# A change to a kernel

A Trainium2 kernel in raw Bass. Each change is traced through the code before it is run; then its result is given, and at the end why.

## The inputs

From the reference program:

~~~python
D_MODEL = 1024
BATCH = 1
SEQ = 256
DEPTH = 2
HEAD_DIM = 64
ROPE_DIM = HEAD_DIM // 4
ROPE_THETA = 500000.0
Q_BLOCK = 128
LN_EPS = 1e-5
DIFF_HEADS = 4
NSA_HEADS = 8
NSA_KV_HEADS = 2
NSA_CMP_LEN = 32
NSA_CMP_STRIDE = 16
NSA_CMP_HIDDEN = 256
NSA_SEL_LEN = 64
NSA_TOPK = 8
NSA_WINDOW = 512
NSA_Q_BLOCK = 64
NSA_N_BRANCH = 3
NSA_BIG = 1e4
NEG = -1e30
FOX_HEADS = D_MODEL // HEAD_DIM
FOX_WIDTH = FOX_HEADS * HEAD_DIM
D_FF = 4 * D_MODEL
ALPHA = (2 * DEPTH) ** 0.25
BETA = (8 * DEPTH) ** -0.25
N_EVEN = (DEPTH + 1) // 2
N_ODD = DEPTH // 2
DIFF_QK = DIFF_HEADS * 2 * HEAD_DIM
DIFF_V = DIFF_HEADS * 2 * HEAD_DIM
NSA_Q = NSA_HEADS * HEAD_DIM
NSA_KV = NSA_KV_HEADS * HEAD_DIM
EVEN_SPLITS = (DIFF_QK, DIFF_QK, DIFF_V, NSA_Q, NSA_KV, NSA_KV, NSA_KV, NSA_KV, NSA_KV, NSA_KV, NSA_HEADS * NSA_N_BRANCH)
EVEN_COLS = sum(EVEN_SPLITS)
EVEN_MIX = DIFF_V + NSA_Q
ODD_SPLITS = (FOX_WIDTH, FOX_WIDTH, FOX_WIDTH, FOX_HEADS)
ODD_COLS = sum(ODD_SPLITS)
DEPTH_2 = 1
def setup_inputs(seed=0):
    out = dict(first_inputs(seed))
    for name, value in second_inputs(seed + 1).items():
        if name != "x":
            out[name + "_2"] = value
    return out
def setup_inputs(seed=0):
    import zlib
    import numpy as np
    out = dict(_drawn_inputs(seed))
    spreads = {}
    factors = {'diff_subln': 3.785,
     'nsa_pe': 3.171,
     'nsa_cmp_b1': 5.353,
     'norm1_g_2': 2.817,
     'attn_sink_2': 64.0}
    for name, (base, spread) in spreads.items():
        noise = np.random.default_rng([zlib.crc32(name.encode()), seed]).standard_normal(out[name].shape)
        drawn = base * np.exp(spread * noise) if base else spread * noise
        out[name] = __import__('jax').numpy.asarray(drawn.astype(out[name].dtype))
    for name, factor in factors.items():
        out[name] = (out[name] * factor).astype(out[name].dtype)
    return out
~~~

## The kernel

This version passes the check below. Parts that the changes do not touch are left out, as marked.

~~~python
from contextlib import ExitStack
import math
import numpy as np
import concourse.bass as bass
from concourse import mybir
F32 = mybir.dt.float32
ALU = mybir.AluOpType
ACT = mybir.ActivationFunctionType
AX = mybir.AxisListType.X
P = 128
D = 1024
T = 256
TT = T // P
KT = D // P
HD = 64
# ... lines 16 to 22 left out
NCMP = (T - 32) // 16 + 1
# ... lines 24 to 37 left out
FIRST = {}
_n = 0
for _name, _count in SECTIONS:
    FIRST[_name] = _n
# ... lines 42 to 52 left out
POSITIONS = {1: 6, 2: 10, 4: 32}
# ... lines 54 to 58 left out
def schedule():
    at, out, chunk = dict(POSITIONS), [], 0
# ... lines 61 to 96 left out
def attention_units():
# ... lines 98 to 104 left out
    for kind in ("slc", "win", "cmp"):
        for qt in range(TT):
            for h in range(8):
                units.append((kind, qt, h, NCMP if kind == "cmp" else P * (qt + 1), h * HD, HD, group))
            group += 1
    for qt in range(TT):
        for h0 in (0, 8):
            for h in range(8):
                units.append(("fox", qt, h0 + h, P * (qt + 1), h * HD, HD, group))
            group += 1
    for qt in range(TT):
        for h in range(8):
            units.append(("loc", qt, h, 2 * T, h * HD, HD, group))
        group += 1
    return units
UNITS = attention_units()
INSTANCES = {"a0": (0, 64), "a1": (64, 96), "a2": (96, 112)}
# ... lines 122 to 128 stand in the diff
    with ExitStack() as ctx:
        def sb(name, shape, dt=F32):
            return ctx.enter_context(nc.sbuf_tensor(name, shape, dt))
        def sem(name):
            return ctx.enter_context(nc.semaphore(name))
# ... lines 134 to 139 left out
        xT = sb("xT", [P, KT, T])
        qk = sb("qk_tiles", [P, 32, T])
# ... lines 142 to 150 left out
        gate3 = sb("gate3", [P, TT, 24])
        vcmp = sb("vcmp", [P, 2, HD])
# ... lines 153 to 157 left out
        ps = ctx.enter_context(nc.psum_tensor("ps", [P, 8, 512], F32))
        s_full = [sem(f"slot_full{i}") for i in range(RING)]
        s_used = sem("chunks_used")
# ... lines 161 to 178 left out
        s_turn = sem("turned_psum")
        s_xT = sem("xT_by_act")
        s_xTv = sem("xT_by_dve")
        s_gates = sem("gates_psum")
# ... lines 183 to 188 stand in the diff
        s_hidsb = sem("cmp_hidden_sbuf")
        s_cmp = sem("cmp_kv_psum")
        s_cmpsb = sem("cmp_kv_sbuf")
        s_crot = sem("cmp_rotated")
        s_ckey = sem("cmp_keys_ready")
# ... lines 194 to 250 left out
        s_pool = sem("pool_chain")
# ... lines 252 to 254 left out
        def C(name, p=P):
            a, w = CONST_AT[name]
            return con[0:p, a:a + w]
        def R(name, p=P):
            a, w = PARAM_AT[name]
            return par[0:p, a:a + w]
# ... lines 261 to 288 left out
        cmpin = qk[:, 24:28, :].rearrange("p a b -> p (a b)")[:, 0:2 * 16 * 2 * NCMP].rearrange(
            "p (j m g n) -> p j m g n", j=2, m=16, g=2)
        kcraw = qk[:, 28, 0:2 * NCMP]
        kcd = qk[:, 28, 32:32 + 2 * NCMP]
        hidT = qk[:, 29, 0:4 * 2 * NCMP].rearrange("p (j t n) -> p j t n", j=2, t=2)
        hrow = qk[:, 30, :]
        kctmp = qk[:, 28, 64:64 + 2 * NCMP]
        foxq = qk[0:66, 0:16, :]
        foxk = qk[0:66, 16:32, :]
        ctxr = qk[:, 24:32, :].rearrange("p a b -> p (a b)").rearrange("p (t f) -> p t f", t=2)
        cT = qk[:, 16:24, :]
        poolmat = y[:].rearrange("p t f -> p (t f)").rearrange("p (g t c) -> p g t c", g=4, t=2)
        dT = qk[:, 9:13, :]
        mod_slot = [v[:].rearrange("p t f -> p (t f)"), qk[:, 8:16, :].rearrange("p a b -> p (a b)"),
                    qk[:, 16:24, :].rearrange("p a b -> p (a b)"), mix[:].rearrange("p t f -> p (t f)")]
        mod_slot = [w.rearrange("p (k n) -> p k n", k=4) for w in mod_slot]
# ... lines 305 to 311 stand in the diff
                  Y_SLOT: y[:].rearrange("p t f -> p (t f)"), XT_SLOT: xT[:].rearrange("p k t -> p (k t)"),
                  PAR_SLOT: par[:, 0:SLOT]}
        moe_slot = lambda i: ring[:, i, :] if i < RING else others[i] if i in others else qslots[:, i - RING, :]
        def used(n):
            if BEFORE_LOOP <= n < BEFORE_LOOP + LOOPED:
                return s_late, n - BEFORE_LOOP + 1
            return s_used, RINGED + n + 1 - (LOOPED if n >= BEFORE_LOOP else 0)
        h2 = mix
        hg = masked[:, 0:2, :].rearrange("p a b -> p (a b)").rearrange("p (k c) -> p k c", k=KT)
# ... lines 321 to 355 left out
        def unit_operands(u):
# ... lines 357 to 359 left out
            half = slice(lo, lo + HD)
# ... lines 361 to 382 left out
        def _(sp):
# ... lines 384 to 389 left out
            with sp.Fori(1, RINGED // RING) as it:
                for s in range(RING):
                    sp.wait_ge(s_used, it * RING + (s - RING + 1))
                    sp.dma_start(ring[:, s, :], d_stream[bass.ds(it * RING + s, 1)].rearrange("o p c -> (o p) c")
                                 ).then_inc(s_full[s], 16)
            for n in range(RINGED // RING * RING, RINGED):
                sp.wait_ge(s_used, n - RING + 1)
# ... lines 397 to 405 left out
            for n_experts, at, chunk0 in SCHEDULE:
# ... lines 407 to 409 left out
                for c in range(3):
                    for a in range(n_experts):
# ... lines 412 to 415 left out
                        elif slot < RING:
                            sp.wait_ge(s_used, RINGED - RING + (slot - RINGED) % RING + 1)
# ... lines 418 to 421 left out
                        elif slot == XT_SLOT:
                            sp.wait_ge(s_used, FIRST["shared"] + 2)
                        elif slot == PAR_SLOT:
                            sp.wait_ge(s_chosen, TT)
                        else:
                            sp.wait_ge(s_odone, UNITS[-1][6] + 1)
# ... lines 428 to 442 left out
        def _(pe):
            def chunk(n, per=0, it=0):
                pe.wait_ge(s_full[n % RING], it * (16 * per) + 16 * (n // RING + 1) if per else 16 * (n // RING + 1))
                return ring[:, n % RING, :]
# ... lines 447 to 468 left out
            def panel(n0, started, jobs, k_per=4, between=None):
                width = SLOT // k_per
                for c in range(KT // k_per):
                    w = chunk(n0 + c).rearrange("p (k n) -> p k n", k=k_per)
                    for kind, src, col, n, bank, off in jobs:
                        for kk in range(k_per):
                            k = c * k_per + kk
                            if kind == "ws":
                                mm = pe.matmul(ps[0:n, bank, off:off + T], w[:, kk, col:col + n], src[:, k, :],
                                               start=bank not in started, stop=k == KT - 1, skip_group_check=True)
                                started.add(bank)
                            else:
                                t = kind
                                mm = pe.matmul(ps[:, bank, off:off + n], src[:, k, t * P:(t + 1) * P],
                                               w[:, kk, col:col + n], start=bank not in started, stop=k == KT - 1,
                                               skip_group_check=True)
                                started.add(bank)
                    mm.then_inc(s_used, 1)
                    if between and c == 0:
# ... lines 488 to 499 stand in the diff
                        for k in range(len(pair[0][1])):
                            for n, (lhs, keys) in enumerate(pair):
                                key, col = keys[k]
# ... lines 503 to 509 stand in the diff
                        nk = UNITS[u][3]
                        pe.wait_ge(s_exp, u + 1)
                        if u >= 2:
                            pe.wait_ge(s_pTsb, u - 1)
                        for t in range((nk + P - 1) // P):
                            n = min(P, nk - t * P)
                            mm = pe.transpose(ps[0:n, 2 + u % 2, t * P:(t + 1) * P], prob[:, u % 4, t * P:t * P + n], ident)
                        mm.then_inc(s_pT, 1)
                    u = i - 4
                    if a <= u < b:
                        _, _, _, vals = unit_operands(u)
                        _, _, _, nk, col, w, g = UNITS[u]
                        pe.wait_ge(s_pTsb, u + 1)
                        if u == group_units(g)[0] and g >= 2:
                            pe.wait_ge(s_odone, g - 1)
                        for t, val in enumerate(vals):
                            n = min(P, nk - t * P)
                            mm = pe.matmul(ps[:, 4 + g % 2, col:col + w], probT[0:n, u % 2, t * P:(t + 1) * P], val,
# ... lines 528 to 533 stand in the diff
                    mm = pe.matmul(ps[:, bank, at + m:at + m + 1], mod_sum[:, f:f + P], C("ones")[:, 0:1],
                                   start=True, stop=True)
                mm.then_inc(s_mps, 1)
            def mod_row(vector):
                for half in range(2):
                    f = vector * D + half * 512
                    mm = pe.matmul(ps[:, 2 * vector + half, :], C("ones"), mod_sum[:, f:f + 512], start=True, stop=True)
                mm.then_inc(s_mps, 1)
            def out_projection(n0, before_last=None):
                ws = [chunk(n0 + c).rearrange("p (k n) -> p k n", k=2) for c in range(4)]
                for q in range(4):
                    if q == 3 and before_last:
                        before_last()
                    t, half = q // 2, q % 2
                    for k in range(KT):
                        mm = pe.matmul(ps[:, q, :], xT[:, k, t * P:(t + 1) * P],
                                       ws[k // 2][:, k % 2, half * 512:(half + 1) * 512], start=k == 0, stop=k == KT - 1)
                        if q == 3 and k % 2 == 1:
                            mm.then_inc(s_used, 1)
                    if q < 3:
                        mm.then_inc(s_quarter, 1)
            def mlp(layer, hook=None):
                n0 = FIRST[f"mlp{layer}"]
                pe_done = layer * 2 * MLP_STEPS
                def step(it, last):
                    for j in range(2):
                        pe.wait_ge(s_relu, it * 2 + (pe_done + EARLY))
                        started = set()
                        for c in range(2):
                            w = chunk(n0 + 2 * j + c, 1, it).rearrange("p (k n) -> p k n", k=4)
                            for m in range(4):
                                bank = 4 + 2 * j + m // 2
                                for kk in range(4):
                                    k = 4 * c + kk
                                    mm = pe.matmul(ps[:, bank, (m % 2) * T:(m % 2 + 1) * T], w[:, kk, m * P:(m + 1) * P],
                                                   xT[:, k, :], start=bank not in started, stop=k == KT - 1,
                                                   skip_group_check=True)
                                    started.add(bank)
                            mm.then_inc(s_used, 1)
                    pe.wait_ge(s_acc, it + (layer * MLP_STEPS + EARLY))
                    ws = []
                    for q in range(4):
                        t, half = q // 2, q % 2
                        for k in range(8):
# ... lines 578 to 583 left out
                            if q == 3 and k % 2 == 1:
                                mm.then_inc(s_used, 1)
# ... lines 586 to 595 left out
            def ws4(bank, src=xT):
                return [("ws", src, m * P, P, bank + m // 2, (m % 2) * T) for m in range(4)]
            def rotate4(rot, s, dst=6):
                for m in range(2):
                    mm = rotate(rot, raw[:, s, 2 * m:2 * m + 2, :], dst + m, 512)
                mm.then_inc(s_rot, 1)
            panel(FIRST["kv_cmp"], set(), [("ws", xT, 0, P, 0, 0), ("ws", xT, P, P, 0, T), ("ws", xT, 2 * P, P, 1, 0),
                                           (0, xT, 3 * P, P, 1, T), (1, xT, 3 * P, P, 1, T + P)])
            panel(FIRST["qk_diff"], set(), ws4(2))
            pe.wait_ge(s_const, 32)
            pe.wait_ge(s_projsb, 1)
            panel(FIRST["qk_diff"] + 2, set(), ws4(0))
            pe.wait_ge(s_projsb, 2)
            rotate4(C("rot1"), 0)
            n0 = FIRST["cmp"]
            pe.wait_ge(s_blk, 4)
            for c in range(2):
                ws = [chunk(n0 + 2 * c + j).rearrange("p (m n) -> p m n", m=8) for j in range(2)]
                for mi in range(8):
                    m = 8 * c + mi
                    for j in range(2):
                        mm = pe.matmul(ps[j * HD:j * HD + 2 * NCMP, 4, 0:256], cmpin[:, j, m, :, :].rearrange("p g n -> p (g n)"),
# ... lines 618 to 623 stand in the diff
                    rows = slice(j * HD, j * HD + 2 * NCMP)
                    for nt in range(2):
# ... lines 626 to 667 stand in the diff
            turn(x, "ln0", warm=LN_WARM)
            wait_xT("ln0")
            mlp(0)
            def x_columns():
# ... lines 672 to 674 left out
            turn(x, "ln1", between=x_columns)
            wait_xT("ln1")
            n0 = FIRST["in_odd"]
            for j in range(4):
                if j == 1:
                    pe.wait_ge(s_msb, 1)
                if j >= 3:
                    pe.wait_ge(s_projsb, 6 + j - 2)
# ... lines 683 to 689 left out
            for j in range(4, 6):
                pe.wait_ge(s_projsb, 6 + j - 2)
                b = 2 * (j % 3)
                panel(n0 + 2 * j, set(), [(t, xT, 0, 512, b + t, 0) for t in range(TT)])
            pe.wait_ge(s_projsb, 12)
# ... lines 695 to 711 left out
            def keys_values(src, col, start):
                for k in range(KT):
                    pe.matmul(ps[:, 2, col:col + T], w[:, k, 0:P], src[:, k, :], start=start and k == 0, stop=k == KT - 1,
                              skip_group_check=True)
# ... lines 716 to 724 left out
            keys_values(xT, 0, False).then_inc(s_used, 1)
# ... lines 726 to 728 left out
            pe.wait_ge(s_projsb, 13)
            rotate(C("rot2"), raw[:, 1, 0, :], 4, T).then_inc(s_rot, 1)
            pe.wait_ge(s_roped, 5)
            panel(n0 + 2, set(), [(t, xT, 0, 512, 4 + t, 0) for t in range(TT)])
            pe.wait_ge(s_projsb, 14)
            rotate4(C("rot2"), 0)
            pe.wait_ge(s_projsb, 15)
# ... lines 736 to 743 left out
            pe.wait_ge(s_roped, 6)
# ... lines 745 to 767 left out
            def shared_up(c, t):
# ... lines 769 to 777 left out
                if t == 1:
                    mm.then_inc(s_used, 1)
# ... lines 780 to 841 left out
            mm.then_inc(s_used, 1)
# ... lines 843 to 849 left out
            def gate_up(n_experts, slots, counts):
                width = P // n_experts
                for c in range(2):
                    ws = []
# ... lines 854 to 857 left out
                    for kk in range(4):
                        k = 4 * c + kk
                        for a in range(n_experts):
                            cols = slice(a * width, (a + 1) * width)
                            mm = pe.matmul(ps[cols, 4, :], hg[:, k, cols], ws[a][:, kk, :], start=k == 0, stop=k == KT - 1,
                                           skip_group_check=True)
# ... lines 864 to 871 left out
            def down(n_experts, slots, buf, counts):
                width = P // n_experts
                ws = []
# ... lines 875 to 878 left out
                for k in range(2):
                    for half in range(2):
                        for a in range(n_experts):
                            mm = pe.matmul(ps[a * width:(a + 1) * width, 5 + half, :],
                                           probT[:, buf, k * P + a * width:k * P + (a + 1) * width],
                                           ws[a][:, k, half * 512:(half + 1) * 512], start=k == 0, stop=k == 1,
                                           skip_group_check=True)
# ... lines 886 to 955 left out
        def _(act):
            chain = [0]
            def link(ins):
                chain[0] += 1
                ins.then_inc(s_act, 1)
                act.wait_ge(s_act, chain[0])
            def panel_done(section, n):
                act.wait_ge(s_used, FIRST[section] + n)
            def take_turn(name, dst, tiles=KT):
                for t in range(TT):
                    act.wait_ge(s_turn, TURN_AT[name] + 2 * t + (1 if tiles == KT else 2))
# ... lines 967 to 974 left out
                    i.then_inc(s_xT, 1)
            def copy(dst, src, **kw):
                return act.activation(dst, src, ACT.Copy, **kw)
            def copy_panel(dst, bank):
# ... lines 979 to 985 stand in the diff
                        nk = UNITS[u][3]
                        act.wait_ge(s_mask, u + 1)
                        if u >= 4:
                            act.wait_ge(s_pT, u - 3)
                        act.activation(prob[:, u % 4, 0:nk], masked[:, u % 4, 0:nk], ACT.Exp, bias=negmax[:, u:u + 1],
                                       scale=-1.0, accum_out=esum[:, u:u + 1]).then_inc(s_exp, 1)
                    if a <= u - 5 < b and group_units(UNITS[u - 5][6])[-1] == u - 5:
                        kind, qt, _, _, _, _, g = UNITS[u - 5]
                        if kind == "loc":
                            act.wait_ge(s_sinkin, qt + 1)
                            act.activation(esink, sinksh, ACT.Exp).then_inc(s_esink, 1)
# ... lines 997 to 1002 stand in the diff
            def std(t=None):
                norms[0] += 1
                act.wait_ge(s_var, norms[0])
                cols = slice(0, TT) if t is None else slice(t, t + 1)
# ... lines 1007 to 1010 left out
            def mean_squares(ready, before, only=None):
                for t in range(TT) if only is None else (only,):
                    act.wait_ge(ready, before + t + 1)
# ... lines 1014 to 1016 left out
            take_turn("x0", xT)
            act.dma_start(con[:, P:], d_consts[:, P:]).then_inc(s_const, 16)
            act.wait_ge(s_const, 32)
            act.activation(csil[:].rearrange("p k c -> p (k c)"), R("cvec"), ACT.Silu).then_inc(s_csil, 1)
            act.wait_ge(s_lam, 1)
            act.activation(lexp, lsum, ACT.Exp).then_inc(s_lexp, 1)
            panel_done("kv_cmp", 2)
            for j in range(2):
                for g in range(2):
                    rows = slice(g * HD, (g + 1) * HD)
                    copy(XS(j)[0:HD, g, :], ps[rows, 0, j * T:(j + 1) * T])
                    i = copy(XS(j)[HD:P, g, 0:T - 1], ps[rows, 0, j * T + 1:(j + 1) * T])
            copy(kvraw[:, 0, :], ps[:, 1, 0:T])
            for t in range(TT):
                i = copy(v[:, t, 512:640], ps[:, 1, T + t * P:T + (t + 1) * P])
            i.then_inc(s_projsb, 1)
            panel_done("qk_diff", 2)
            copy_panel(raw[:, 0], 2).then_inc(s_projsb, 1)
            panel_done("qk_diff", 4)
            copy_panel(raw[:, 1], 0).then_inc(s_projsb, 1)
            panel_done("cmp", 4)
# ... lines 1038 to 1043 stand in the diff
                    i = act.activation(hidT[:, j, nt, :], ps[:, 4 + j, nt * 32:nt * 32 + 2 * NCMP],
                                       ACT.Gelu_apprx_tanh, bias=R("b1")[:, 2 * j + nt:2 * j + nt + 1])
            i.then_inc(s_hidsb, 1)
            panel_done("v_diff", 2)
# ... lines 1048 to 1064 stand in the diff
            take_turn("ln0", xT)
            def mlp(layer):
                with act.Fori(0, MLP_STEPS) as it:
                    for j in range(2):
                        base = layer * 2 * MLP_STEPS
                        act.wait_ge(s_used, it * 8 + (FIRST[f"mlp{layer}"] + 2 * j + 2))
# ... lines 1071 to 1076 left out
            take_turn("ln1", xT)
            for j in range(6):
                panel_done("in_odd", 2 * j + 2)
# ... lines 1080 to 1090 left out
                i.then_inc(s_projsb, 1)
# ... lines 1092 to 1110 left out
            for i in range(2):
                act.wait_ge(s_mps, 3 + i)
                copy(gaterow[:, 1 - i, :], ps[:, 2 * (1 - i):2 * (1 - i) + 2, :].rearrange("p a b -> p (a b)")).then_inc(s_msb, 1)
# ... lines 1114 to 1123 left out
            i.then_inc(s_projsb, 1)
            panel_done("in_2", 3)
            copy_panel(raw[:, 0], 0).then_inc(s_projsb, 1)
# ... lines 1127 to 1129 left out
            i.then_inc(s_projsb, 1)
            act.wait_ge(s_dps, 1)
            copy_panel(dT, 4).then_inc(s_dsb, 1)
            act.wait_ge(s_mps, 5)
            copy(modT[:, 16:32, 0], ps[:, 0, 0:16]).then_inc(s_msb, 1)
# ... lines 1135 to 1142 left out
            def gates(t, bank):
                act.wait_ge(s_rps, t + 1)
                act.activation(score[:, t, :], ps[:, bank, 0:NEXP], ACT.Sigmoid).then_inc(s_score, 1)
            def take_h2(t):
                for half in range(2):
                    act.wait_ge(s_h2, 2 * t + half + 1)
                    copy(h2[:, t, half * 512:(half + 1) * 512], ps[:, 2 * t + half, :]).then_inc(s_h2sb, 1)
# ... lines 1150 to 1161 left out
            copy(weightT, ps[E, 0, 0:256]).then_inc(s_wT, 1)
            def take_gathered(n, bank=5):
                act.wait_ge(s_gather, n)
                copy(hg[:, 0:4, :].rearrange("p k c -> p (k c)"), ps[:, bank, :]).then_inc(s_hga, 1)
            def block_silu(n, gate_up_used, down_used):
# ... lines 1167 to 1170 left out
                copy(yslot[:, 0:512], ps[:, 5, :]).then_inc(s_ya, 1)
# ... lines 1172 to 1186 left out
        def _(dve):
            chain = [0]
            def link(ins):
                chain[0] += 1
                ins.then_inc(s_dve, 1)
                dve.wait_ge(s_dve, chain[0])
# ... lines 1193 to 1205 left out
            def rope(out, src, banks, cos, sin, tiles, tmp=None):
                for m in range((tiles + 1) // 2):
                    n = min(2, tiles - 2 * m)
                    s3 = [P, n, T]
                    o, i0 = out[:, 2 * m:2 * m + n, :], src[:, 2 * m:2 * m + n, :]
                    rot = ps[:, banks + m, 0:n * T].rearrange("p (a c) -> p a c", a=n)
                    part = (probT[:, 0, 0:n * T] if tmp is None else tmp).rearrange("p (a c) -> p a c", a=n)
                    dve.tensor_tensor(o, i0, cos.unsqueeze(1).to_broadcast(s3), ALU.mult)
                    link(dve.tensor_tensor(part, rot, sin.unsqueeze(1).to_broadcast(s3), ALU.mult))
                    i = dve.tensor_tensor(o, o, part, ALU.add)
                    if 2 * m + n < tiles:
                        link(i)
                return i
# ... lines 1219 to 1224 left out
            def take_group(g):
# ... lines 1226 to 1230 left out
                if kind == "loc":
                    dve.tensor_tensor(sinksh, R("sink"), negmax[:, a:a + n], ALU.add).then_inc(s_sinkin, 1)
# ... lines 1233 to 1270 left out
            def norm_diff():
                def variance():
                    dve.tensor_scalar(drms, dms, 1.0 / P, LN_EPS, ALU.mult, ALU.add).then_inc(s_var, 1)
                def root():
                    dve.wait_ge(s_std, 1)
                    inv_sqrt(drs, drms, dstd, dnw)
                    link(dve.tensor_scalar(drs, drs, 1.0 - LAM_INIT, None, ALU.mult))
                def scale(t, gain):
                    dif = mix[:, t, 0:512].rearrange("p (h w) -> p h w", h=4)
                    by = R("subln").unsqueeze(1) if gain else drs[:, 4 * t:4 * t + 4].unsqueeze(2)
                    return lambda: link(dve.tensor_tensor(dif, dif, by.to_broadcast([P, 4, P]), ALU.mult))
                return {DIFF_NORM_AT: variance, DIFF_NORM_AT + 2: root} | {
                    DIFF_NORM_AT + 3 + 2 * t + gain: scale(t, gain) for t in range(TT) for gain in range(2)}
            def attention(name, hooks):
                a, b = INSTANCES[name]
                for i in range(a, b + 6):
                    if i < b:
                        kind, qt, h, nk, _, _, _ = UNITS[i]
                        _, _, mask, _ = unit_operands(i)
                        dve.wait_ge(s_sc, i + 1)
                        if i >= 4:
                            dve.wait_ge(s_exp, i - 3)
                        first = negsink[:, h:h + 1] if kind == "loc" else 1e38
                        dve.tensor_tensor_reduce(out=masked[:, i % 4, 0:nk], in0=scores(i)[:, 0:nk], in1=mask,
                                                 scale=-1.0 if kind == "fox" else -SCALE, scalar=first,
                                                 op0=ALU.add, op1=ALU.min, accum_out=negmax[:, i:i + 1]).then_inc(s_mask, 1)
                    u = i - 3
                    if a <= u < b:
                        nk = UNITS[u][3]
                        n = P if nk >= P else nk
                        w = P * ((nk + P - 1) // P)
                        dve.wait_ge(s_pT, u + 1)
                        dve.tensor_copy(probT[0:n, u % 2, 0:w], ps[0:n, 2 + u % 2, 0:w]).then_inc(s_pTsb, 1)
                    u = i - 5
                    if a <= u < b and u == group_units(UNITS[u][6])[-1]:
                        take_group(UNITS[u][6])
                    if i - a in hooks:
                        hooks[i - a]()
# ... lines 1309 to 1349 left out
            def residual(section, before, norm):
                for q in range(4):
# ... lines 1352 to 1354 left out
                    else:
                        dve.wait_ge(s_used, FIRST[section] + 4)
# ... lines 1357 to 1376 left out
            def mlp(layer, norm, hook=None):
# ... lines 1378 to 1381 left out
                def step(it, last):
# ... lines 1383 to 1389 left out
                    for q in range(4):
                        if q < 3:
                            dve.wait_ge(s_quarter, it * 3 + (3 * layer * (MLP_STEPS + 1) + 3 + q + 1))
                        else:
                            dve.wait_ge(s_used, it * 8 + (FIRST[f"mlp{layer}"] + 8))
                        half = y[:, q // 2, (q % 2) * 512:(q % 2 + 1) * 512]
# ... lines 1396 to 1427 left out
            link(dve.tensor_scalar(negsink[:], R("sink"), -1.0, None, ALU.mult))
# ... lines 1429 to 1431 left out
            dve.tensor_scalar(thresholds, C("iota1")[:, 0:UNIT_ROUNDS], float(UNIT), -float(UNIT), ALU.mult, ALU.add)
            dve.memset(kept[:], 3e30)
            dve.tensor_scalar(ecol, C("place1"), -1.0, None, ALU.add)
            dve.tensor_scalar(keymul, C("place1"), float(FIXED), float(NEXP), ALU.is_gt, ALU.mult)
            link(dve.tensor_scalar(keyadd, C("place1"), float(FIXED), 1e6, ALU.is_le, ALU.mult))
            link(dve.scalar_tensor_tensor(out=keyadd, in0=keyadd, scalar=float(NEXP), in1=C("place1"), op0=ALU.add,
                                          op1=ALU.subtract))
            dve.wait_ge(s_rot, 1)
            rope(qk[:, 0:4, :], raw[:, 0], 6, C("cos1"), C("sin1"), 4).then_inc(s_roped, 1)
# ... lines 1441 to 1476 stand in the diff
            normed()
            take_turn("ln0", xT)
            mlp(0, lambda t: layer_norm(t, vec[:, 1, :], vec[:, 3, :], s_vecB, 32))
            normed()
            take_turn("ln1", xT)
# ... lines 1482 to 1485 left out
            for c in range(2):
                i = dve.scalar_tensor_tensor(out=amod[:, 8 * c:8 * c + 8], in0=modT[:, 8:16, c], scalar=1.0, in1=R("norm1"),
# ... lines 1488 to 1525 left out
            dve.wait_ge(s_rot, 5)
# ... lines 1527 to 1530 left out
            i.then_inc(s_roped, 1)
            dve.wait_ge(s_rot, 6)
            dve.wait_ge(s_roped, 5)
            rope(qk[:, 0:4, :], raw[:, 0], 6, C("cos2"), C("sin2"), 4).then_inc(s_roped, 1)
# ... lines 1535 to 1541 left out
            for q in range(4):
# ... lines 1543 to 1545 left out
                else:
                    dve.wait_ge(s_used, FIRST["out_2"] + 4)
# ... lines 1548 to 1672 left out
            dve.tensor_scalar(perm, C("expert", NEXP), place, None, ALU.is_equal).then_inc(s_perm, 1)
# ... lines 1674 to 1712 left out
        def _(pool):
            def row(dst, src, s):
                pool.dma_start(dst, src.to_broadcast([P, D])).then_inc(s, 16)
            pool.wait_ge(s_const, 32)
            pool.wait_ge(s_projsb, 1)
            pe3 = R("pe").rearrange("p (j m) -> p j m", j=2)
            for j in range(2):
                for g in range(2):
                    pool.tensor_copy(cmpin[:, j, :, g, :], windows(XS(j), g)).then_inc(s_pool, 1)
                    pool.wait_ge(s_pool, 2 * j + g + 1)
                    pool.tensor_tensor(cmpin[:, j, :, g, :], cmpin[:, j, :, g, :],
                                       pe3[:, j, :].unsqueeze(2).to_broadcast([P, 16, NCMP]), ALU.add).then_inc(s_blk, 1)
# ... lines 1725 to 1734 left out
                               ).then_inc(s_ada[c], 16)
            def load_modulation_later(layer):
                per = MOD_CHUNKS[layer]
                with pool.Fori(1, MLP_STEPS) as it:
# ... lines 1739 to 1744 stand in the diff
                pool.dma_start(mod_slot[c], d_ada[c].rearrange("p (k n) -> p k n", k=4)).then_inc(s_ada[c], 16)
            pool.wait_ge(s_normed, 1)
            row(vec[:, 0, :], d_gain[1, 0:1, :], s_vecA)
            row(vec[:, 2, :], d_bias[1, 0:1, :], s_vecA)
# ... lines 1749 to 1755 left out
            pool.wait_ge(s_odone, UNITS[INSTANCES["a1"][1] - 1][6] + 1)
# ... lines 1757 to 1770 left out
def rope_tables(positions_and_freqs, rows):
    n = len(positions_and_freqs[0][0])
    cos, sin = np.ones((rows, n)), np.zeros((rows, n))
    for pos, inv, at in positions_and_freqs:
        ang = inv[:, None] * pos[None, :]
        for half in range(2):
# ... lines 1777 to 1779 left out
def rotation(pairs):
    rot = np.zeros((P, P))
    for at, half in pairs:
# ... lines 1783 to 1896 left out
~~~

## The check

Each version is built for the chip and then run in the instruction-level simulator with its race detector on. The run must end, and the outputs must be finite and agree with the reference within bounds. A version can fail by a data race, a semaphore race, a deadlock, NaN or inf, wrong values, a read of memory that it has not written, or a refusal by the build. The simulator fills memory that was never written with NaN and refuses most reads of bytes that still belong to an earlier tile. The race detector takes semaphore waits and drains, with what follows from them, as order. Queue order serves between TensorE's matmuls and transposes, except in the row-tile case below; on another engine it does not order a compute instruction's write after an earlier compute instruction's read, whatever the distance. It also counts as data races, when nothing orders them, two engines on one PSUM bank and 32-partition quadrant, reads included; two matmuls from different row tiles of one tiling mode into one bank and quadrant; and two Pool instructions in which different Q7 cores both read or both write the same 16 partitions, the cores being counted from each operand's start partition. A wait on an engine's compute instruction covers its earlier compute instructions. Most reads of SBUF or PSUM bytes last written under another tensor's name are refused, padding included.

## Change 1, to the kernel above

~~~diff
--- before.py
+++ after.py
@@ -122,7 +122,9 @@
 LN_WARM = (0, 3)
 START_WARM = 2
 DIFF_NORM_AT = 40
-ROPE_AT = 5
+KEYS_AT = 6
+KV_ROPE_AT = 8
+ROPE_AT = (13, 16)
 def group_units(g):
     return [u for u, unit in enumerate(UNITS) if unit[6] == g]
 def build(nc, d_stream, d_params, d_consts, d_pool, d_x, d_ctx, d_gain, d_bias, d_ada, d_bada, d_final, d_out):
@@ -183,6 +185,13 @@
         s_projsb = sem("proj_sbuf")
         s_rot = sem("rotated_psum")
         s_roped = sem("roped")
+        s_gate = sem("branch_gates")
+        s_qps = sem("first_queries_psum")
+        s_qhalf = sem("first_queries_sbuf")
+        s_rotb = sem("second_queries_rotated")
+        s_part = sem("query_sine_parts")
+        s_ropeb = sem("second_queries_roped")
+        s_kvroped = sem("keys_values_roped")
         s_blk = sem("cmp_blocks")
         s_hrow = sem("cmp_hidden_rows")
         s_hps = sem("cmp_hidden_psum")
@@ -305,7 +314,8 @@
         mod_sum = pairs[:].rearrange("p a b -> p (a b)")
         kvraw = qk[:, 18:20, :]
         raw2 = qk[:, 20:24, :]
-        ropetmp = qk[:, 24:26, :].rearrange("p a b -> p (a b)")
+        ropetmp = [qk[:, 24 + 2 * m:26 + 2 * m, :] for m in range(2)]
+        kvtmp = qk[:, 30:32, :].rearrange("p a b -> p (a b)")
         qslots = qk[:].rearrange("p a b -> p (a b)").rearrange("p (s c) -> p s c", c=SLOT)
         tables = CONST_AT["rot1"][0]
         others = {VEC_SLOT: vec[:, 2:4, :].rearrange("p a f -> p (a f)"), CON_SLOT: con[:, tables:tables + SLOT],
@@ -488,12 +498,17 @@
                         between()
             def rotate(rot, src, bank, n):
                 return pe.matmul(ps[:, bank, 0:n], rot, src, start=True, stop=True)
-            def attention(name):
+            def attention(name, pieces=None):
                 a, b = INSTANCES[name]
                 for i in range(a, b + 4):
                     if i < b and i % 2 == 0:
                         if UNITS[i][0] == "slc" and UNITS[i - 1][0] == "diff":
                             pe.wait_ge(s_roped, 4)
+                            pe.wait_ge(s_ckey, 2)
+                        if UNITS[i][0] == "slc" and UNITS[i - 3][0] == "diff":
+                            pe.wait_ge(s_part, 2)
+                        if UNITS[i][0] == "slc" and UNITS[i][2] == 4:
+                            pe.wait_ge(s_ropeb, 1)
                         if i >= 2:
                             pe.wait_ge(s_mask, i if UNITS[i][0] == "diff" or i < 18 else i - 2)
                         pair = [unit_operands(i + n)[:2] for n in range(2)]
@@ -503,7 +518,7 @@
                                 mm = pe.matmul(scores(i + n)[:, col:col + key.shape[1]], lhs, key, start=True, stop=True)
                                 if k == len(keys) - 1:
                                     mm.then_inc(s_sc, 1)
-                        if i < a + 4:
+                        if i < a + 4 and not pieces:
                             keep_warm(START_WARM, 4 + (UNITS[a][6] + 1) % 2)
                     u = i - 3
                     if a <= u < b:
@@ -528,6 +543,8 @@
                                            start=t == 0, stop=t == len(vals) - 1)
                         if u == group_units(g)[-1]:
                             mm.then_inc(s_o, 1)
+                    for piece in (pieces or {}).get(i - a, ()):
+                        piece()
             def mod_columns(first, tiles, bank, at=0):
                 for m in range(tiles):
                     f = first + m * P
@@ -618,6 +635,12 @@
                                        ws[j][:, mi, :], start=m == 0, stop=m == 15, skip_group_check=True)
                         if mi == 7:
                             mm.then_inc(s_used, 1)
+            pe.wait_ge(s_projsb, 3)
+            for t in range(TT):
+                for k in range(KT):
+                    mm = pe.matmul(ps[:, 1, t * 24:(t + 1) * 24], xT[:, k, t * P:(t + 1) * P],
+                                   R("wgate")[:, k * 24:(k + 1) * 24], start=k == 0, stop=k == KT - 1)
+            mm.then_inc(s_gates, 1)
             def turn_hidden():
                 pe.wait_ge(s_hrow, 1)
                 for j in range(2):
@@ -626,42 +649,70 @@
                         mm = pe.transpose(ps[:, 4 + j, nt * 32:nt * 32 + 2 * NCMP],
                                           hrow[rows, nt * P:(nt + 1) * P], ident[rows, rows])
                 mm.then_inc(s_hps, 1)
+                pe.wait_ge(s_roped, 1)
+                rotate4(C("rot1"), 1)
             panel(FIRST["v_diff"], set(), [(t, xT, 0, 512, 2 + t, 0) for t in range(TT)],
                   between=turn_hidden)
-            pe.wait_ge(s_roped, 1)
-            pe.wait_ge(s_projsb, 3)
-            rotate4(C("rot1"), 1)
-            pe.wait_ge(s_hidsb, 1)
-            for nt in range(2):
-                mm = pe.matmul(ps[:, 5, 0:2 * NCMP], R("w2k")[:, nt * P:(nt + 1) * P], hidT[:, 0, nt, :],
-                               start=nt == 0, stop=nt == 1)
-            for g in range(2):
+            def compressed():
+                pe.wait_ge(s_hidsb, 1)
                 for nt in range(2):
-                    mm = pe.matmul(ps[0:NCMP, 5, 64 + g * HD:64 + (g + 1) * HD], hidT[:, 1, nt, g * NCMP:(g + 1) * NCMP],
-                                   R("w2v")[:, nt * HD:(nt + 1) * HD], start=nt == 0, stop=nt == 1)
-            mm.then_inc(s_cmp, 1)
-            panel(FIRST["kv_win"], set(), [("ws", xT, 0, P, 0, 0), (0, xT, P, P, 0, T), (1, xT, P, P, 0, T + P)], 8)
-            pe.wait_ge(s_cmpsb, 1)
-            for t in range(TT):
+                    mm = pe.matmul(ps[:, 7, 0:2 * NCMP], R("w2k")[:, nt * P:(nt + 1) * P], hidT[:, 0, nt, :],
+                                   start=nt == 0, stop=nt == 1)
+                for g in range(2):
+                    for nt in range(2):
+                        mm = pe.matmul(ps[0:NCMP, 7, 64 + g * HD:64 + (g + 1) * HD], hidT[:, 1, nt, g * NCMP:(g + 1) * NCMP],
+                                       R("w2v")[:, nt * HD:(nt + 1) * HD], start=nt == 0, stop=nt == 1)
+                mm.then_inc(s_cmp, 1)
+            def window_keys(k0):
+                w = chunk(FIRST["kv_win"]).rearrange("p (k n) -> p k n", k=8)
+                for k in range(k0, k0 + 4):
+                    pe.matmul(ps[:, 6, 0:T], w[:, k, 0:P], xT[:, k, :], start=k == 0, stop=k == KT - 1, skip_group_check=True)
+            def window_values(t):
+                w = chunk(FIRST["kv_win"]).rearrange("p (k n) -> p k n", k=8)
                 for k in range(KT):
-                    mm = pe.matmul(ps[:, 5, 256 + t * 24:256 + (t + 1) * 24], xT[:, k, t * P:(t + 1) * P],
-                                   R("wgate")[:, k * 24:(k + 1) * 24], start=k == 0, stop=k == KT - 1)
-            mm.then_inc(s_gates, 1)
-            rotate(C("rot1"), kcraw, 4, 2 * NCMP).then_inc(s_crot, 1)
-            pe.wait_ge(s_projsb, 4)
-            started = set()
+                    mm = pe.matmul(ps[:, 6, T + t * P:T + (t + 1) * P], xT[:, k, t * P:(t + 1) * P], w[:, k, P:2 * P],
+                                   start=False, stop=k == KT - 1, skip_group_check=True)
+                if t == TT - 1:
+                    mm.then_inc(s_used, 1)
+            def rotate_compressed():
+                pe.wait_ge(s_cmpsb, 1)
+                rotate(C("rot1"), kcraw, 7, 2 * NCMP).then_inc(s_crot, 1)
             def rotate_kv():
                 pe.wait_ge(s_projsb, 5)
-                rotate(C("rot1"), kvraw, 1, 512).then_inc(s_rot, 1)
-            panel(FIRST["q_nsa"], started, ws4(2), between=rotate_kv)
-            pe.wait_ge(s_projsb, 6)
+                rotate(C("rot1"), kvraw, 6, 512).then_inc(s_rot, 1)
+            def queries(half, c, mm2):
+                if c == 0 and mm2 == 0:
+                    if half == 0:
+                        pe.wait_ge(s_ckey, 2)
+                    else:
+                        pe.wait_ge(s_kvroped, 1)
+                w = chunk(FIRST["q_nsa"] + c).rearrange("p (k n) -> p k n", k=4)
+                m = 2 * half + mm2
+                for kk in range(4):
+                    k = 4 * c + kk
+                    mm = pe.matmul(ps[:, 7 - half, mm2 * T:(mm2 + 1) * T], w[:, kk, m * P:(m + 1) * P], xT[:, k, :],
+                                   start=k == 0 and mm2 == 0, stop=k == KT - 1, skip_group_check=True)
+                if half == 0 and c == 1 and mm2 == 1:
+                    mm.then_inc(s_qps, 1)
+                if half == 1 and mm2 == 1:
+                    mm.then_inc(s_used, 1)
+            def rotate_queries(half):
+                if half == 0:
+                    pe.wait_ge(s_qhalf, 1)
+                else:
+                    pe.wait_ge(s_projsb, 6)
+                mm = rotate(C("rot1"), raw2[:, 2 * half:2 * half + 2, :], 7 - half, 512)
+                mm.then_inc(s_rotb if half else s_rot, 1)
+            pe.wait_ge(s_gate, 1)
             pe.wait_ge(s_roped, 2)
-            for m in range(2):
-                mm = rotate(C("rot1"), raw2[:, 2 * m:2 * m + 2, :], 6 + m, 512)
-            mm.then_inc(s_rot, 1)
-            pe.wait_ge(s_roped, 3)
-            pe.wait_ge(s_ckey, 2)
-            attention("a0")
+            attention("a0", {
+                0: [compressed, lambda: window_keys(0)], 1: [lambda: window_keys(4)], 2: [lambda: window_values(0),
+                                                                                         lambda: pe.wait_ge(s_projsb, 4)],
+                3: [lambda: window_values(1)], 4: [rotate_compressed], 5: [lambda: queries(0, 0, 0)],
+                6: [rotate_kv, lambda: queries(0, 0, 1)], 7: [lambda: queries(0, 1, 0)], 8: [lambda: queries(0, 1, 1)],
+                9: [lambda: queries(1, 0, 0)], 10: [lambda: queries(1, 0, 1)],
+                11: [lambda: rotate_queries(0), lambda: queries(1, 1, 0)], 12: [lambda: queries(1, 1, 1)],
+                14: [lambda: rotate_queries(1)]})
             turn(mix, "mix0")
             wait_xT("mix0")
             out_projection(FIRST["out_even"])
@@ -979,7 +1030,7 @@
                 for m in range(2):
                     i = copy(dst[:, 2 * m:2 * m + 2, :], ps[:, bank + m, :].rearrange("p (a c) -> p a c", a=2))
                 return i
-            def exps(name):
+            def exps(name, hooks=None):
                 a, b = INSTANCES[name]
                 for u in range(a, b + 6):
                     if u < b:
@@ -997,6 +1048,8 @@
                     if u == DIFF_NORM_AT:
                         act.wait_ge(s_var, 1)
                         act.activation(dstd, drms, ACT.Sqrt).then_inc(s_std, 1)
+                    if hooks and u - a in hooks:
+                        hooks[u - a]()
             def warm():
                 act.activation(warmed, C("ones")[:, 0:1], ACT.Sqrt)
             norms = [1]
@@ -1038,6 +1091,8 @@
             for j in range(2):
                 i = copy(hrow[j * HD:j * HD + 2 * NCMP, :], ps[j * HD:j * HD + 2 * NCMP, 4, 0:256])
             i.then_inc(s_hrow, 1)
+            act.wait_ge(s_gates, 1)
+            act.activation(gate3[:], ps[:, 1, 0:48].rearrange("p (t c) -> p t c", t=2), ACT.Sigmoid).then_inc(s_gate, 1)
             act.wait_ge(s_hps, 1)
             for j in range(2):
                 for nt in range(2):
@@ -1048,17 +1103,31 @@
             for t in range(TT):
                 i = copy(v[:, t, 0:512], ps[:, 2 + t, :])
             i.then_inc(s_projsb, 1)
-            act.wait_ge(s_cmp, 1)
-            copy(vcmp[0:NCMP, :, :], ps[0:NCMP, 5, 64:64 + 2 * HD].rearrange("p (g d) -> p g d", g=2)).then_inc(s_ckey, 1)
-            copy(kcraw, ps[:, 5, 0:2 * NCMP]).then_inc(s_cmpsb, 1)
-            act.wait_ge(s_gates, 1)
-            copy(kvraw[:, 1, :], ps[:, 0, 0:T])
-            for t in range(TT):
-                copy(v[:, t, 640:768], ps[:, 0, T + t * P:T + (t + 1) * P])
-            act.activation(gate3[:], ps[:, 5, 256:304].rearrange("p (t c) -> p t c", t=2), ACT.Sigmoid).then_inc(s_projsb, 1)
-            panel_done("q_nsa", 2)
-            copy_panel(raw2, 2).then_inc(s_projsb, 1)
-            exps("a0")
+            def take_compressed():
+                act.wait_ge(s_cmp, 1)
+                copy(vcmp[0:NCMP, :, :], ps[0:NCMP, 7, 64:64 + 2 * HD].rearrange("p (g d) -> p g d", g=2)).then_inc(s_ckey, 1)
+                copy(kcraw, ps[:, 7, 0:2 * NCMP]).then_inc(s_cmpsb, 1)
+            def take_window():
+                panel_done("kv_win", 1)
+                copy(kvraw[:, 1, :], ps[:, 6, 0:T])
+                for t in range(TT):
+                    i = copy(v[:, t, 640:768], ps[:, 6, T + t * P:T + (t + 1) * P])
+                i.then_inc(s_projsb, 1)
+            def take_queries(half):
+                if half == 0:
+                    act.wait_ge(s_qps, 1)
+                else:
+                    panel_done("q_nsa", 2)
+                copy(raw2[:, 2 * half:2 * half + 2, :], ps[:, 7 - half, :].rearrange("p (a c) -> p a c", a=2)
+                     ).then_inc(s_projsb if half else s_qhalf, 1)
+            def spread_keys(j, g):
+                act.wait_ge(s_kvroped, 2)
+                for o in range(2):
+                    i = copy(qk[o * HD:(o + 1) * HD, 12 + 2 * j + g, :], qk[g * HD:(g + 1) * HD, 16 + j, :])
+                if j == 1 and g == 1:
+                    i.then_inc(s_roped, 1)
+            exps("a0", {2: take_compressed, 5: take_window, 10: lambda: take_queries(0), 14: lambda: take_queries(1)} | {
+                (11, 12, 13, 15)[2 * j + g]: (lambda j=j, g=g: spread_keys(j, g)) for j in range(2) for g in range(2)})
             warm()
             take_turn("mix0", xT)
             stds()
@@ -1441,36 +1510,30 @@
             dve.wait_ge(s_rot, 2)
             dve.wait_ge(s_roped, 1)
             rope(qk[:, 4:8, :], raw[:, 1], 6, C("cos1"), C("sin1"), 4).then_inc(s_roped, 1)
-            dve.wait_ge(s_crot, 1)
-            dve.tensor_tensor(kcd, kcraw, C("cosc"), ALU.mult)
-            link(dve.tensor_tensor(kctmp, ps[:, 4, 0:2 * NCMP], C("sinc"), ALU.mult))
-            dve.tensor_tensor(kcd, kcd, kctmp, ALU.add).then_inc(s_ckey, 1)
-            dve.wait_ge(s_rot, 3)
-            dve.wait_ge(s_roped, 2)
-            link(rope(qk[:, 16:18, :], kvraw, 1, C("cos1"), C("sin1"), 2))
-            for j in range(2):
-                for g in range(2):
-                    for o in range(2):
-                        i = dve.tensor_copy(qk[o * HD:(o + 1) * HD, 12 + 2 * j + g, :], qk[g * HD:(g + 1) * HD, 16 + j, :])
-            i.then_inc(s_roped, 1)
-            def rope_nsa(m):
-                two = slice(2 * m, 2 * m + 2)
-                o, src = qk[:, 8:12, :][:, two], raw2[:, two]
-                part = ropetmp.rearrange("p (a c) -> p a c", a=2)
-                rot = ps[:, 6 + m, :].rearrange("p (a c) -> p a c", a=2)
-                cos, sin = (C(n).unsqueeze(1).to_broadcast([P, 2, T]) for n in ("cos1", "sin1"))
-                def rotated():
+            def rope_compressed():
+                dve.wait_ge(s_crot, 1)
+                dve.tensor_tensor(kcd, kcraw, C("cosc"), ALU.mult)
+                link(dve.tensor_tensor(kctmp, ps[:, 7, 0:2 * NCMP], C("sinc"), ALU.mult))
+                dve.tensor_tensor(kcd, kcd, kctmp, ALU.add).then_inc(s_ckey, 1)
+            def rope_kv():
+                dve.wait_ge(s_rot, 3)
+                two = [P, 2, T]
+                cos, sin = (C(n).unsqueeze(1).to_broadcast(two) for n in ("cos1", "sin1"))
+                part = kvtmp.rearrange("p (a c) -> p a c", a=2)
+                dve.tensor_tensor(part, ps[:, 6, :].rearrange("p (a c) -> p a c", a=2), sin, ALU.mult).then_inc(s_kvroped, 1)
+                link(dve.tensor_tensor(qk[:, 16:18, :], kvraw, cos, ALU.mult))
+                dve.wait_ge(s_kvroped, 1)
+                dve.tensor_tensor(qk[:, 16:18, :], qk[:, 16:18, :], part, ALU.add).then_inc(s_kvroped, 1)
+            def rotated_queries(half):
+                if half == 0:
                     dve.wait_ge(s_rot, 4)
-                    link(dve.tensor_tensor(part, rot, sin, ALU.mult))
-                def add():
-                    i = dve.tensor_tensor(o, o, part, ALU.add)
-                    if m == 0:
-                        link(i)
-                    else:
-                        i.then_inc(s_roped, 1)
-                return {ROPE_AT + 3 * m: lambda: link(dve.tensor_tensor(o, src, cos, ALU.mult)),
-                        ROPE_AT + 3 * m + 1: rotated, ROPE_AT + 3 * m + 2: add}
-            attention("a0", rope_nsa(0) | rope_nsa(1) | norm_diff())
+                else:
+                    dve.wait_ge(s_rotb, 1)
+                sin = C("sin1").unsqueeze(1).to_broadcast([P, 2, T])
+                dve.tensor_tensor(ropetmp[half], ps[:, 7 - half, :].rearrange("p (a c) -> p a c", a=2), sin, ALU.mult
+                                  ).then_inc(s_part, 1)
+            attention("a0", {KEYS_AT: rope_compressed, KV_ROPE_AT: rope_kv, ROPE_AT[0]: lambda: rotated_queries(0),
+                             ROPE_AT[1]: lambda: rotated_queries(1)} | norm_diff())
             rows_ready(2)
             take_turn("mix0", xT)
             residual("out_even", 0, lambda t: layer_norm(t, vec[:, 0, :], vec[:, 2, :], s_vecA, 32))
@@ -1739,6 +1802,14 @@
                     for c in range(per):
                         pool.wait_ge(s_mod, it * MOD_OPS + (layer * MOD_OPS * MLP_STEPS - MOD_OPS + (c + 1) * MOD_OPS // per))
                         load_modulation(c, it * per + (c + layer * MOD_CHUNKS[0] * MLP_STEPS))
+            for half, ready in enumerate((s_qhalf, s_projsb)):
+                out = qk[:, 8 + 2 * half:10 + 2 * half, :]
+                pool.wait_ge(ready, 6 if half else 1)
+                pool.tensor_tensor(out, raw2[:, 2 * half:2 * half + 2, :], C("cos1").unsqueeze(1).to_broadcast([P, 2, T]),
+                                   ALU.mult).then_inc(s_pool, 1)
+                pool.wait_ge(s_pool, 5 + half)
+                pool.wait_ge(s_part, half + 1)
+                pool.tensor_tensor(out, out, ropetmp[half], ALU.add).then_inc(s_ropeb if half else s_roped, 1)
             pool.wait_ge(s_odone, UNITS[INSTANCES["a0"][1] - 1][6] + 1)
             start_sums(0, ((0, 0, 2), (2, 0, 2)))
             for c in range(MOD_CHUNKS[0]):
~~~

### Trace

1. The diff, hunk by hunk.
 - Constants: `KEYS_AT = 6`, `KV_ROPE_AT = 8`, `ROPE_AT = (13, 16)`.
 - Seven new semaphores: s_gate, s_qps, s_qhalf, s_rotb, s_part, s_ropeb, s_kvroped.
 - `ropetmp` becomes two views of qk slots 24:26 and 26:28; `kvtmp` is slots 30:32.
 - TensorE `attention` gains `pieces`, run at the end of each trip, and waits on s_ckey, s_part and s_ropeb at slc units.
 - The gate matmuls move to bank 1, and `rotate4(C("rot1"), 1)` moves into `turn_hidden`.
 - Compressed keys (bank 7), window keys and values (bank 6) and NSA queries (banks 7 and 6) become pieces of "a0".
 - ScalarE `exps` gains hooks; gate3 moves earlier; copies and `spread_keys` become hooks.
 - VectorE: the compressed-key rope, kv rope and query sine parts become hooks of its `attention`.
 - Pool: cosine products and adds for the queries, counting s_pool 5 and 6.

2. Gates. TensorE waits `pe.wait_ge(s_projsb, 3)`, the third ScalarE increment, which follows `copy_panel(raw[:, 1], 0)` out of banks 0 and 1. Bank 1 is therefore drained before the gate matmuls write columns 0:48. Each t is a closed group: the start of t=1 clears written bits for the bank but not data, as the Trainium skill's PSUM page states, and t=0 is already complete. ScalarE reads after s_gates, and TensorE waits `s_gate, 1` before "a0". That closes.

3. The moved `rotate4`. It writes banks 6 and 7 after `pe.wait_ge(s_roped, 1)`, VectorE's last read of the first rotation. raw[:, 1] was covered by s_projsb 3. VectorE reads after s_rot 2 and gives s_roped 2, which TensorE awaits before "a0". Banks 6 and 7 are free for `compressed` and `window_keys`.

4. Unit numbers. slc, win and cmp give 3 × 2 × 8 = 48 units, fox 32 and loc 16. `INSTANCES` puts a0 at 0..63 and a1 at 64..95, so 64 − 48 = 16 units precede slc. Those lines are left out, but the kind tested for there is "diff": units 0..15. Unit 16 is the first slc.

5. Which trips issue scores? TensorE has `if i < b and i % 2 == 0`, so trip 0 issues units 0 and 1, trip 2 issues 2 and 3, trip 4 issues 4 and 5, trip 6 issues 6 and 7. Each unit's last matmul does `mm.then_inc(s_sc, 1)`. After trip 4, s_sc can reach 6 and no more until trip 6.

6. Pieces at trips 0 to 4.
 - Trip 0: `compressed` waits s_hidsb, given by ScalarE before `exps`.
 - Trip 2: `s_projsb, 4` is the v copy, also before `exps`; it also guards banks 2 and 3 before the first transpose at trip 3.
 - Trip 4: `rotate_compressed` waits s_cmpsb 1, from `take_compressed` at ScalarE u=2. That trip needs s_mask 3, meaning VectorE i=2 with s_sc 3, issued at TensorE trip 2. It progresses.
 - Window values use `start=False` in bank 6 columns T.., whose bits the key matmul's start cleared, so they overwrite first and then add. Sound.

7. Trip 5: `5: [lambda: queries(0, 0, 0)]`. With c=0, mm2=0 and half=0 it runs `pe.wait_ge(s_ckey, 2)` first. Who brings s_ckey to 2? One increment is ScalarE's vcmp copy in `take_compressed`. The other is VectorE's `dve.tensor_tensor(kcd, kcd, kctmp, ALU.add).then_inc(s_ckey, 1)` in `rope_compressed`, hooked at `KEYS_AT`, which is 6.

8. Can VectorE reach hook 6 while TensorE stands in trip 5? The hook test `if i - a in hooks` is at the end of VectorE's trip. For i=6 the trip starts with `dve.wait_ge(s_sc, i + 1)`, that is s_sc ≥ 7. The seventh s_sc increment belongs to unit 6, whose matmul TensorE issues in trip 6, behind the piece of trip 5 on its own queue. VectorE i=5 passes (s_sc 6, s_exp 2, s_pT 3 from the trip-5 transpose, which precedes the piece), then i=6 stops.
 TensorE waits for s_ckey 2, which needs VectorE's i=6; VectorE waits for s_sc 7, which needs TensorE's trip 6. No other printed line increments s_ckey within this stretch. Nothing breaks the cycle.

9. Could the third engine release it? ScalarE supplies only the first s_ckey increment. At u=6 it waits s_mask 7, which needs VectorE's i=6 mask, so it stops too. Pool waits s_qhalf 1, which `take_queries(0)` gives at ScalarE u=10. All of them stand behind the same pair.

10. A second look at the same kind of placement: `UNITS[i][0] == "slc" and UNITS[i - 3][0] == "diff"`. At i=18 it tests unit 15, diff. At i=16 it tests unit 13, also diff, so `pe.wait_ge(s_part, 2)` already stands before unit 16's scores. The second s_part increment is `rotated_queries(1)` at VectorE hook 16, after `dve.wait_ge(s_sc, 17)`, and the 17th s_sc increment is unit 16. This is another closed cycle, later than the one at trip 5.

11. Remaining counts.
 - s_projsb: v gives 4, window 5, second query half 6, then in_odd starts at 7 as its waits expect.
 - s_used: one for kv_win, and two for q_nsa from half 1 at c=0 and c=1, as `panel` gave.
 - s_rot: 3 by `rotate_kv`, 4 by `rotate_queries(0)`.
 - s_roped 3 and 4 come from ScalarE and Pool in either order, and the wait for 4 needs both.
 - s_pool 5 and 6 follow the four of the cmpin loop, provided that lines 1725 to 1734, left out, add none.

12. Operands and bytes met before trip 5. Pool's new operands are all SBUF, as the Trainium skill requires of GpSimd. `kcraw` is in slot 28, while cmpin fills 2·16·2·15 = 960 columns of slots 24 to 27, so they do not overlap. Bank 4 is written at trip 4 after s_hidsb covered the Gelu reads. `kvtmp` and `ropetmp` are first written at hooks 8 and 13, past the stop. The position of XS and the banks of `scores` are in left-out lines.

13. Weighing. No race or unwritten read shows in the printed lines before trip 5. The cycle of s_ckey 2 against s_sc 7 holds on every schedule, because both waits sit in fixed queue order; the s_part cycle at unit 16 stands behind it. The forecast is that the run stops in the first attention instance with TensorE, VectorE and ScalarE all waiting: a deadlock.

Verdict before the run: it deadlocks (chance of passing: 3 in 100).

### Result

The version deadlocked.

~~~text
DeadlockException: Deadlock detected!
simulate(): machine quiescent with 6 timeline(s) still parked — deadlock:
  Core 0: DVE waits for PE, PE waits for DVE.
  The program has branches, so an instruction said to be still to come may never run.
  Core 0: DVE is stuck at I-7694 (EventSemaphore, just before kernel.py:1363): scores_psum (Sem153) is 6 and must be >= 7. PE I-2592 (Matmult, kernel.py:518) would add 1, but comes 5 instructions after I-2586, where PE is stuck; 105 more instructions would add to it.
  Core 0: PE is stuck at I-2586 (EventSemaphore, just before kernel.py:693): cmp_keys_ready (Sem152) is 1 and must be >= 2. DVE I-7702 (TensorTensor, kernel.py:1517) would add 1, but comes 6 instructions after I-7694, where DVE is stuck.
  Core 0: SP is stuck at I-9875 (FusedRegOps, just before kernel.py:403): chunks_used (Sem108) is 13 and must be >= 14. PE I-2652 (Matmult, kernel.py:693) would add 1, but comes 47 instructions after I-2586, where PE is stuck; 233 more instructions would add to it.
  Core 0: ACT is stuck at I-6829 (EventSemaphore, just before kernel.py:1041): masked_ready (Sem154) is 6 and must be >= 7. DVE I-10175 (ISA, kernel.py:1363) would add 1, but comes 2 instructions after I-7694, where DVE is stuck; 105 more instructions would add to it.
  Core 0: PL is stuck at I-9732 (TensorTensor, kernel.py:1808): first_queries_sbuf (Sem140) is 0 and must be >= 1. ACT I-6844 (Activation, kernel.py:1028) would add 1, but comes 10 instructions after I-6829, where ACT is stuck.
~~~

## Trying a fix

Steps 7 and 8 found this: PE is held by cmp_keys_ready 1 of 2, DVE by scores_psum 6 of 7. `KEYS_AT` must precede trip 6. Step 10's cycle has the same slip: `ROPE_AT[1]` must precede unit 16. Moving hooks keeps every bank guard.

~~~diff
--- before.py
+++ after.py
@@ -123,7 +123,7 @@
 START_WARM = 2
 DIFF_NORM_AT = 40
-KEYS_AT = 6
+KEYS_AT = 5
 KV_ROPE_AT = 8
-ROPE_AT = (13, 16)
+ROPE_AT = (13, 15)
 def group_units(g):
     return [u for u, unit in enumerate(UNITS) if unit[6] == g]
~~~

Hook 5 needs only s_sc 6, s_pT 3 and s_crot 1, all issued before the piece of trip 5 waits. Hook 15 needs s_sc 16, s_pT 13 and s_rotb 1, all issued before unit 16. No count or bank changes. The later handoffs, s_kvroped, s_qhalf, s_projsb 6 and s_ropeb, also recount as reachable. The remaining risk is a race behind the first stop, in slots used by left-out lines such as XS. Chance of passing: 83 in 100.

The patched version passed the check.

The passing run confirms that both cycles are gone once both hooks move; neither line was run alone, nor the patched version on a chip. It cures the fault. "Must" is too strong twice: the query piece could move to trip 6, and the s_part wait to unit 18 if `scores`, left out, allows it. "Needs only" omits s_exp 2; hook 15 also needs s_exp 12. Unit 16 still waits for both sine parts.

## Why change 1 failed

The deciding rule comes from the code: each engine's waits stand in fixed program order, so a wait inside a trip may need nothing queued behind it. Before the change the rotations stood ahead of `attention("a0")`, and the one query wait inside it, s_roped 4 at unit 16, was met by VectorE's hook 10. A chip would hang too; the Trainium skill's "Debugging Trainium Hangs" page lists unsatisfiable semaphore waits as a cause (not run on a chip).

The trace in hindsight. Steps 7 and 8 decided it, and step 5 supplied the count of 6. Step 9 also foresaw ScalarE waiting for s_mask 7 and Pool for s_qhalf 1, as the message shows.

The second fault, in step 10, follows from the code, but the failing run stopped before it, so no message shows it. In the patched version hook 15 stands ahead of unit 16, and the run passes.

Step 4's diff kind, step 11's s_pool count and step 12's XS and `scores` touch left-out lines. The pass shows no fault there but does not print them.

To carry over. When work is moved into per-trip hooks on several engines, take each wait inside a trip, in a hook or not, and find the trip in which its producer runs; then check that no wait ahead of the producer on its own queue needs, directly or through another engine, an instruction queued behind the first wait. Here scores come only on even trips, which sets the counts.
